# A change to a kernel

A Trainium2 kernel in raw Bass. Each change is traced through the code before it is run; then its result is given, and at the end why.

## The inputs

From the reference program:

~~~python
D_MODEL = 1024
BATCH = 1
SEQ = 1024
DEPTH = 1
CHUNK = 64
N_MEM = 256
EPS = 1e-6
GDN_HEADS = 4
GDN_DK = 128
GDN_DV = 128
CONV_K = 4
DSA_HEADS = 8
DSA_HD = 64
IDX_HEADS = 16
IDX_HD = 64
TOPK_MAX = 256
XA_HEADS = 4
XA_HD = 128
D_FF = ((8 * D_MODEL + 3 * 256 - 1) // (3 * 256)) * 256
GDN_KEY_DIM = GDN_HEADS * GDN_DK
GDN_VAL_DIM = GDN_HEADS * GDN_DV
GDN_CONV_CH = 2 * GDN_KEY_DIM + GDN_VAL_DIM
DSA_DIM = DSA_HEADS * DSA_HD
IDX_Q_DIM = IDX_HEADS * IDX_HD
IN_SPLITS = (GDN_CONV_CH, GDN_VAL_DIM, GDN_HEADS, GDN_HEADS,
             DSA_DIM, DSA_DIM, DSA_DIM, IDX_Q_DIM, IDX_HD, IDX_HEADS)
D_IN = GDN_CONV_CH + GDN_VAL_DIM + 2 * GDN_HEADS + 3 * DSA_DIM + IDX_Q_DIM + IDX_HD + IDX_HEADS
D_MIX = GDN_VAL_DIM + DSA_DIM
XA_DIM = XA_HEADS * XA_HD
kernel_name = "hybrid_gdn_dsa_memxattn_block"
_drawn_inputs = setup_inputs
def setup_inputs(seed: int = 0) -> dict:
    key = jax.random.key(seed)
    ks = jax.random.split(key, 24)
    f32 = jnp.float32
    def dense(k, fan_in, fan_out):
        return jax.random.normal(k, (DEPTH, fan_in, fan_out), f32) * fan_in ** -0.5
    def gain(k, n):
        return 1.0 + 0.02 * jax.random.normal(k, (DEPTH, n), f32)
    x = jax.random.normal(ks[0], (BATCH, SEQ, D_MODEL), f32)
    mem = jax.random.normal(ks[1], (BATCH, N_MEM, D_MODEL), f32)
    dt = jnp.exp(jax.random.uniform(ks[6], (DEPTH, GDN_HEADS), f32, np.log(1e-3), np.log(1e-1)))
    return {
        "x": x,
        "mem": mem,
        "g_mix": gain(ks[2], D_MODEL),
        "w_in": dense(ks[3], D_MODEL, D_IN),
        "conv_w": jax.random.normal(ks[4], (DEPTH, CONV_K, GDN_CONV_CH), f32) * CONV_K ** -0.5,
        "a_log": jnp.log(jax.random.uniform(ks[5], (DEPTH, GDN_HEADS), f32, 1.0, 16.0)),
        "dt_bias": dt + jnp.log(-jnp.expm1(-dt)),
        "g_gdn_out": gain(ks[7], GDN_DV),
        "g_q_dsa": gain(ks[8], DSA_HD),
        "g_k_dsa": gain(ks[9], DSA_HD),
        "w_out": dense(ks[10], D_MIX, D_MODEL),
        "g_xattn": gain(ks[11], D_MODEL),
        "g_mem": gain(ks[12], D_MODEL),
        "w_xq": dense(ks[13], D_MODEL, XA_DIM),
        "w_xkv": dense(ks[14], D_MODEL, 2 * XA_DIM),
        "g_xq": gain(ks[15], XA_HD),
        "g_xk": gain(ks[16], XA_HD),
        "w_xo": dense(ks[17], XA_DIM, D_MODEL),
        "g_ffn": gain(ks[18], D_MODEL),
        "w_gu": dense(ks[19], D_MODEL, 2 * D_FF),
        "w_down": dense(ks[20], D_FF, D_MODEL),
    }
def setup_inputs(seed=0):
    import zlib
    import numpy as np
    out = dict(_drawn_inputs(seed))
    spreads = {}
    factors = {'g_gdn_out': 6.555,
     'g_q_dsa': 8.0,
     'g_k_dsa': 8.0,
     'g_xattn': 8.0,
     'g_mem': 8.0,
     'g_xq': 8.0,
     'g_xk': 8.0,
     'g_ffn': 4.264}
    for name, (base, spread) in spreads.items():
        noise = np.random.default_rng([zlib.crc32(name.encode()), seed]).standard_normal(out[name].shape)
        drawn = base * np.exp(spread * noise) if base else spread * noise
        out[name] = __import__('jax').numpy.asarray(drawn.astype(out[name].dtype))
    for name, factor in factors.items():
        out[name] = (out[name] * factor).astype(out[name].dtype)
    return out
~~~

## The kernel

This version passes the check below. Parts that the changes do not touch are left out, as marked.

~~~python
from contextlib import ExitStack
import concourse.bass as bass
from concourse import mybir
F32 = mybir.dt.float32
F32R = mybir.dt.float32r
ALU = mybir.AluOpType
ACT = mybir.ActivationFunctionType
AX = mybir.AxisListType.X
P = 128
SEQ, D, N_MEM = 1024, 1024, 256
CHUNK = 64
KT = D // P
TT = SEQ // P
BANK = 512
HALVES = SEQ // BANK
EPS = 1e-6
GH, GD = 4, 128
SH, SD = 8, 64
IH = 16
TOPK = 256
XH = 4
D_FF = 2816
KB = 1024
BIG = 1e30
TAKEN = -3e38
N_SMALL = 88
C_QKV, C_Z, C_B, C_DQ, C_DK, C_DV, C_IQ, C_IK = 0, 1536, 2048, 2056, 2568, 3080, 3592, 4616
EOFF = [P * t * (t + 1) // 2 for t in range(TT + 1)]
PAIRS = [(7, 2), (6, 3), (5, 4)]
ROUNDS = TOPK // 8
FFG = D_FF // 256
RING = 3
class Steps:
    def __init__(self, sem, names):
        self.sem, self.names, self.n = sem, list(names), 0
        self.at = {x: i + 1 for i, x in enumerate(self.names)}
    def value(self, name, rnd=0):
        return rnd * len(self.names) + self.at[name]
    def mark(self, ins, name, rnd=0):
        self.n += 1
        assert self.n == self.value(name, rnd), (name, rnd, self.n)
        ins.then_inc(self.sem, 1)
        return ins
    def wait(self, eng, name, rnd=0):
        eng.wait_ge(self.sem, self.value(name, rnd))
def chunks(n):
    return [(c, min(BANK, n - c)) for c in range(0, n, BANK)]
def build_layer(nc, x, mem, g_mix, w_in, conv_w, a_log, dt_bias, g_gdn_out, g_q_dsa, g_k_dsa, w_out,
                g_xattn, g_mem, w_xq, w_xkv, g_xq, g_xk, w_xo, g_ffn, w_gu, w_down, out):
    ctx = ExitStack()
    with ctx:
        base = (nc.sbuf_base + 63) // 64 * 64
        def at(name, shape, kb, dt=F32):
            return nc.alloc_sbuf_tensor_at(name, shape, dt, offset=base + int(kb * KB))
        def sem(name):
            return ctx.enter_context(nc.semaphore(name))
        def steps(name, names):
            return Steps(sem(name), names)
        ps = ctx.enter_context(nc.psum_tensor("ps", [P, 8, BANK], F32))
        z_dram = nc.dram_tensor("z_spill", (GH, P, SEQ), F32, kind="Internal").ap()
        kv_dram = nc.dram_tensor("kv_spill", (P, 2 * 4 * N_MEM), F32, kind="Internal").ap()
        d_dram = nc.dram_tensor("dsa_spill", (12, P, SEQ), F32, kind="Internal").ap()
        cur = [0.0]
        def small(name, cols):
            t = at(name, [P, cols], cur[0])
            cur[0] += (cols * 4 + 31) // 32 * 32 / KB
            return t
# ... lines 68 to 94 left out
        sm8 = small("sm8", 64)
# ... lines 96 to 98 left out
        WR = at("WR", [P, RING, 1024], 20)
        WS = at("WS", [P, RING, 2, 1024], 32, F32R)
        HS = at("HS", [P, 2, KT, SEQ], 56, F32R)
        X = at("X", [P, TT, D], 120)
# ... lines 103 to 109 left out
        QKV = at("QKV", [P, 12, SEQ], 120)
# ... lines 111 to 126 left out
        S = at("S", [P, 2, BANK], 116)
# ... lines 128 to 135 left out
        yB = at("yB", [P, 4, SEQ], 152)
        vtok = at("vtok", [P, TT, BANK], 56)
        L = at("L", [P, 3, 2, SEQ], 72)
        PT = at("PT", [P, 2, 2, SEQ], 116)
        KW = at("KW", [P, 2, 1024], 168)
        M0 = at("M0", [P, 2, D], 176)
        MT = at("MT", [P, KT, N_MEM], 184)
# ... lines 143 to 152 left out
        AS = at("AS", [P, 2, 2, SEQ], 168, F32R)
# ... lines 154 to 158 left out
        def cols_of(w, c, n=P):
            return w[:, bass.ds(c, n)].rearrange("(k p) c -> p k c", p=P)
        units = ["small"]
        units += [cols_of(w_in0, C_IQ + a * P) for a in range(8)]
        N_QKV = len(units)
        units += [cols_of(w_in0, C_QKV + a * P) for a in range(12)]
        N_Z = len(units)
        units += [cols_of(w_in0, C_Z + a * P) for a in range(4)]
        units += [cols_of(w_in0, C_DQ + a * P) for a in range(12)]
        N_OUT = len(units)
        units += [w_out0[k * P:(k + 1) * P, :] for k in range(8)]
        N_KV = len(units)
        units += [cols_of(w_xq0, a * P) for a in range(4)]
        N_XO = len(units)
        units += [w_xo0[k * P:(k + 1) * P, :] for k in range(4)]
        N_FF = len(units)
        PER = 6
# ... lines 176 to 184 left out
        UPS_FF, PAIRS_FF = len(ups), len(pairs)
# ... lines 186 to 202 left out
        def meet(i, eng):
            meetings[i] += 1
            eng.drain().then_inc(met, 1)
            eng.wait_ge(met, 3 * meetings[i])
        a_chain, d_chain, p_chain = sem("act_chain"), sem("dve_chain"), sem("pool_chain")
        linked = {"a": 0, "d": 0, "p": 0}
        def link(key, eng, chain, ins):
            linked[key] += 1
            ins.then_inc(chain, 1)
            eng.wait_ge(chain, linked[key])
        class Norm:
            def __init__(self, tag, X, n, dst, ready, nb=4):
                self.X, self.n, self.dst, self.ready, self.nb = X, n, dst, ready, nb
                self.ss, self.sd, self.rs, self.xn, self.tr, self.hi, self.lo = (
                    sem(f"{tag}_{x}") for x in ("ss", "sd", "rs", "xn", "tr", "hi", "lo"))
            def bank(self, t, j):
                return 2 * (t % self.nb) + j
        def dst_of(m, part, t, j):
            return m.dst[:, part, 4 * j:4 * j + 4, t * P:(t + 1) * P]
        def blocks(bank):
            return ps[:, bank, :].rearrange("p (k c) -> p k c", c=P)
        def norm_act(act, m, after=None):
            def evac(t):
                for j in range(2):
                    act.wait_ge(m.tr, 2 * t + j + 1)
                    act.activation(dst_of(m, 0, t, j), blocks(m.bank(t, j)), ACT.Copy).then_inc(m.hi, 1)
            for t in range(m.n):
                m.ready(act, t)
# ... lines 231 to 242 left out
        def norm_dve_lo(dve, m, t):
            for j in range(2):
                dve.wait_ge(m.hi, 2 * t + j + 1)
                dve.tensor_tensor(dst_of(m, 1, t, j), blocks(m.bank(t, j)),
                                  dst_of(m, 0, t, j).bitcast(F32), ALU.subtract).then_inc(m.lo, 1)
        def norm_dve_tile(dve, m, t, g_count):
            if t == 0:
                dve.wait_ge(gB_in, 16 * g_count)
            dve.wait_ge(m.sd, t + 1)
            dve.reciprocal(rs[:, t:t + 1], sd[:, t:t + 1]).then_inc(m.rs, 1)
            dve.wait_ge(m.rs, t + 1)
            if t >= 2:
                dve.wait_ge(m.tr, 2 * (t - 1))
            dve.scalar_tensor_tensor(xn[:, t % 2, :], m.X[:, t, :], rs[:, t:t + 1], gB[:, :],
                                     ALU.mult, ALU.mult).then_inc(m.xn, 1)
            if t:
                norm_dve_lo(dve, m, t - 1)
        def norm_dve(dve, m, g_count):
            for t in range(m.n):
                norm_dve_tile(dve, m, t, g_count)
            norm_dve_lo(dve, m, m.n - 1)
        def norm_pe_tile(pe, m, t):
            pe.wait_ge(m.xn, t + 1)
            if t >= m.nb:
                pe.wait_ge(m.lo, 2 * (t + 1 - m.nb))
            for j in range(2):
                for k in range(4):
                    mm = pe.transpose(ps[:, m.bank(t, j), k * P:(k + 1) * P],
                                      xn[:, t % 2, (4 * j + k) * P:(4 * j + k + 1) * P], ident[:, :])
                mm.then_inc(m.tr, 1)
        def norm_pe(pe, m):
            for t in range(m.n):
                norm_pe_tile(pe, m, t)
# ... lines 276 to 290 left out
        def up_bank(n, half):
            return ps[:, 2 * (ups[n] % 2) + half, :]
        def down_pe(pe, slots, split, blk, lhs, ready, after=None):
            for r in range(4):
                for s in range(2):
# ... lines 296 to 299 left out
                    for q in range(4):
                        t, h = (4 * r + q) // 2, q % 2
                        if s == 0 and (r or blk is not None):
                            pe.wait_ge(down_add, (0 if blk is None else blk) + 4 * r + q - 3)
                        whi, wlo = (WS[:, slots[s], a, h * BANK:(h + 1) * BANK] for a in (0, 1))
# ... lines 305 to 313 left out
        def down_dve(dve, blk, first=False, after=None):
            for o in range(16):
                t, h = o // 2, o % 2
                dve.wait_ge(down_out, blk + o + 1)
                if not first:
                    dve.wait_ge(down_add, blk + o - 15)
                xs = X[:, t, h * BANK:(h + 1) * BANK]
                dve.tensor_tensor(xs, xs, ps[:, 4 + o % 4, :], ALU.add).then_inc(down_add, 1)
                if after and h:
                    after(t)
        small_ev = sem("small_evac")
# ... lines 325 to 330 left out
        PER_A = len(entries) // 8
        PER_J = PER_A // 2
# ... lines 333 to 345 left out
        LV = range(1, 6)
# ... lines 347 to 350 left out
        gp = steps("gdn_pe", ["k0", "k1", "v0", "v1", "GQ", "diff", "db0", "db1", "x0"]
                   + [f"{x}{s}" for s in LV for x in (("y", "zt", "z") if s < 5 else ("y", "zt"))] + ["w0", "w1"])
        gd = steps("gdn_dve", ["nk0", "kd0", "nk1", "kd1", "vb0", "vb1", "A1", "Q1", "qd0", "qd1", "TT0"]
                   + [f"{x}{s}" for s in LV for x in (("TT", "T") if s < 5 else ("TT",))])
        ga = steps("gdn_act", ["gA", "gQ", "e0", "e1"] + [f"y{s}" for s in LV] + ["w0", "w1"])
        gl = steps("gdn_pool", ["gM", "gU", "bM", "A", "Q", "X0", "T0"] + [f"X{s}" for s in LV])
        sp_, sd_ = steps("scan_pe", ["v", "s", "o"]), steps("scan_dve", ["S"])
        sa_, sl_ = steps("scan_act", ["vn", "ot"]), steps("scan_pool", ["Sl"])
        tp = steps("gpost_pe", [f"tr{i}" for i in range(TT)])
        T_ON = 6
        td = steps("gpost_dve", ["r0"] + [f"on0{h}" for h in range(4)] + ["r1"] + [f"on1{h}" for h in range(4)]
                   + [f"y{i}" for i in range(TT)])
        ta = steps("gpost_act", [f"q{t}" for t in range(T_ON)] + ["sd0"] + [f"q{t}" for t in range(T_ON, TT)] + ["sd1"])
        z_in = sem("z_in")
        qk_in = [sem(f"qk_in{i}") for i in range(3)]
        d0p = steps("d0_pe", [f"st{e}" for e in range(16)] + [f"bc{e}" for e in range(16)])
        d0a = steps("d0_act", [f"sq{e}" for e in range(16)] + ["sd"])
        d0d = steps("d0_dve", ["rs"] + [f"n{e}" for e in range(16)])
        v_tr, v_ev = sem("v_tr"), sem("v_ev")
        lg, Lw, ex, rcp, nrm = (sem("dsa_" + x) for x in ("lg", "L", "exp", "r", "norm"))
        ptr, pta, ptd, pvd, dyb = (sem("dsa_" + x) for x in ("ptr", "pt_act", "pt_dve", "pv", "y"))
        duos = [(t, a) for t in range(TT) for a in range(SH // 2)]
        pt0 = [0]
        for t, a in duos:
            pt0.append(pt0[-1] + 2 * len(chunks((t + 1) * P)))
        def pt_banks(i):
            t = duos[i][0]
            per = chunks((t + 1) * P)
            return [(pt0[i] + hp * len(per) + k, hp, c, w) for hp in range(2) for k, (c, w) in enumerate(per)]
        def pt_bank(m):
            return (4, 5, 7)[m % 3]
        def pt_free(eng, m):
            if m % 2 == 0:
                eng.wait_ge(pta, m // 2 + 1)
            else:
                eng.wait_ge(ptd, m // 2 + 1)
        hs_hi, hs_lo = sem("hs_hi"), sem("hs_lo")
        xr_in = sem("x_again")
        xkp = steps("xk_pe", ["stat", "v0", "v1", "bc0", "bc1"])
        xka = steps("xk_act", ["sq", "sd", "v0", "v1"])
        xkd = steps("xk_dve", ["rs", "n0", "n1"])
        x0p = steps("xq_pe", [f"st{u}" for u in range(4)])
        x0a = steps("xq_act", [f"sq{u}" for u in range(4)] + ["sd"])
# ... lines 394 to 400 left out
        def bc(ap, shape):
            return ap.to_broadcast(shape)
        PREP = ["in", "gq", "mask", "decay", "x0"] + [f"{x}{s}" for s in LV for x in "yz"] + ["w"]
        def half_unit(e):
            u, half = e // 2, e % 2
            return u, (kD if u < 4 else qD)[:, u % 4, half * BANK:(half + 1) * BANK], half
        DSA_PARTS = {0: ("top", 0, 0), 1: ("top", 0, 0), 2: ("on", 0, 0), 3: ("sq", 0, 8), 4: ("sq", 8, 16),
# ... lines 408 to 423 left out
        MEET_MIX, MEET_DSA = 1, 4
# ... lines 425 to 427 left out
            def load(n, view=None, split_at=None):
                if n >= RING:
                    sp.wait_ge(w_split, n + 1 - RING)
                slot = n % RING
                if n == 0:
                    for c, w, d in ((C_IK, 80, 0), (C_B, 8, 80)):
                        sp.dma_start(WR[:, 0, 0:KT * N_SMALL].rearrange("p (k c) -> p k c", c=N_SMALL)[:, :, d:d + w],
                                     cols_of(w_in0, c, w)).then_inc(landed[0], 16)
                elif N_OUT <= n < N_KV or n >= N_XO:
                    sp.dma_start(WR[:, slot, :], units[n]).then_inc(landed[slot], 16)
                else:
                    sp.dma_start(WR[:, slot, :].rearrange("p (k c) -> p k c", c=P), units[n]).then_inc(landed[slot], 16)
            xv = x[0].rearrange("(t p) d -> p t d", p=P)
            def load_kv(a):
                if a >= 2:
                    sp.wait_ge(kv_done, a - 1)
                sp.dma_start(KW[:, a % 2, :].rearrange("p (k c) -> p k c", c=P),
                             cols_of(w_xkv0, a * P)).then_inc(kw_in[a % 2], 16)
# ... lines 446 to 507 left out
        def _(pool):
            def step(ins):
                link("p", pool, p_chain, ins)
            def select(tile, pattern, base_, cm, op=ALU.is_ge, fill=0.0):
                step(pool.affine_select(out=tile, in_=tile, pattern=pattern, compare_op=op, fill=fill,
                                        base=base_, channel_multiplier=cm))
# ... lines 514 to 524 left out
            def split(n_split, slot, land, free, cols):
                pool.wait_ge(landed[slot], land)
                if free is not None:
                    pool.wait_ge(free[0], free[1])
                hi, lo, w = WS[:, slot, 0, 0:cols], WS[:, slot, 1, 0:cols], WR[:, slot, 0:cols]
                pool.tensor_tensor(hi, w, bc(zero1[:, 0:1], [P, cols]), ALU.add).then_inc(w_hi, 1)
                pool.wait_ge(w_hi, n_split + 1)
                pool.tensor_tensor(lo, w, hi.bitcast(F32), ALU.subtract).then_inc(w_split, 1)
            def split_of(n):
                free = None
                if n >= RING:
                    kind, count = freed[n - RING]
                    free = (unit_done, count) if kind == "up" else (down_out, 16 * count)
                split(n, n % RING, landed_at[n], free, KT * N_SMALL if n == 0 else 1024)
# ... lines 539 to 564 left out
            def v8(ap):
                return ap.rearrange("p (u c) -> p u c", c=CHUNK)
            def mask_of(m):
                return bc(m.unsqueeze(1), [P, 8, CHUNK])
            def prep(b, part):
                B = b % 2
# ... lines 571 to 602 left out
            def scan_s(c):
                if c + 1 == SEQ // CHUNK:
                    return
                l0 = 32 * ((c + 1) % 2) + 4 * ((c + 1) // 2)
                sd_.wait(pool, "S", c)
                sl_.mark(pool.tensor_tensor(Sl[:, :].rearrange("p (h c) -> p h c", c=P),
                                            S[:, (c + 1) % 2, :].rearrange("p (h c) -> p h c", c=P),
                                            bc(lastb[:, l0:l0 + 4].unsqueeze(2), [P, 4, P]), ALU.mult), "Sl", c)
            gdn_order(prep, lambda c: None, scan_s, lambda part, e0, e1: None)
            for i, (t, a) in enumerate(duos):
                for hp in range(2):
                    j = 2 * i + hp
                    pool.wait_ge(rcp, j + 1)
                    p = L[:, i % 3, hp, 0:(t + 1) * P]
                    pool.tensor_tensor(p, p, bc(sm8[:, 16 + j % 8:17 + j % 8], [P, (t + 1) * P]), ALU.mult).then_inc(nrm, 1)
            for n in range(N_OUT + RING, N_FF):
                split_of(n)
# ... lines 620 to 631 left out
        def tap(u, k):
            return cols_t[:, k * 12 + u:k * 12 + u + 1]
        gO, gK, gXQ, gXK, gXKQ = (cols_t[:, c:c + 1] for c in (48, 50, 54, 52, 55))
        def wcol(c0, n):
            return wba[:, :].rearrange("p (t c) -> p t c", c=24)[:, :, c0:c0 + n]
        def th(t, c0=0):
            return t[:, c0:c0 + 32].rearrange("p (t h) -> p t h", h=4)
        def rows_of(c):
            r0 = CHUNK * (c % 2)
            return c // 4, slice(r0, r0 + CHUNK), r0, 4 * ((c % 4) // 2)
        @block.tensor
        def _(pe):
# ... lines 644 to 695 left out
                def dots(i):
                    e = a * PER_A + i
                    _, j, t, c, w = entries[e]
                    if e >= 4:
                        pe.wait_ge(relu_out, e - 3)
                    for part in range(2):
                        mm = pe.matmul(ps[:, 4 + e % 4, 0:w], qI[:, a % 2, j, t * P:(t + 1) * P],
                                       kI[:, part, c:c + w], start=(part == 0), stop=(part == 1))
                    mm.then_inc(dots_out, 1)
                steps_k = HALVES * KT - 1
                def between(i):
                    for j in range(i * PER_A // steps_k, (i + 1) * PER_A // steps_k):
                        dots(j)
# ... lines 709 to 739 left out
            def per_unit(b, fn):
                for ul in range(8):
                    for par in range(2):
                        r = slice(CHUNK * par, CHUNK * par + CHUNK)
                        mm = fn(ul, par, r)
                return mm
            def prep(b, part):
                B = b % 2
# ... lines 748 to 759 left out
                    def gq(bank, src):
                        def fn(ul, par, r):
                            c0 = (2 * b + ul // 4) * P + par * CHUNK
                            c = slice(c0, c0 + CHUNK)
                            return pe.matmul(ps[r, bank, ul * CHUNK:(ul + 1) * CHUNK], QKV[:, 4 + ul % 4, c],
                                             QKV[:, src + ul % 4, c], start=True, stop=True)
                        return fn
# ... lines 767 to 787 left out
                    def tri(bank, lhs, rhs):
                        return per_unit(b, lambda ul, par, r: pe.matmul(
                            ps[r, bank, ul * CHUNK:(ul + 1) * CHUNK], lhs[r, ul * CHUNK:(ul + 1) * CHUNK],
                            rhs[r, ul * CHUNK:(ul + 1) * CHUNK], start=True, stop=True))
# ... lines 792 to 812 left out
            def scan_v(c):
                b, r, r0, u0 = rows_of(c)
                B = b % 2
# ... lines 816 to 838 left out
            def scan_s(c):
                b, r, r0, u0 = rows_of(c)
                B = b % 2
# ... lines 842 to 846 left out
                for h in range(4):
                    mm = pe.matmul(ps[r, 5, h * P:(h + 1) * P], QKm[r, B, (u0 + h) * CHUNK:(u0 + h + 1) * CHUNK],
                                   vn[r, h * P:(h + 1) * P], start=(c == 0 and h == 0), stop=(h == 3),
                                   skip_group_check=True)
                sp_.mark(mm, "o", c)
            def dsa(part, e0, e1):
                for e in range(e0, e1):
# ... lines 854 to 861 left out
                    elif part == "bc":
# ... lines 863 to 865 left out
                        for q in range(4):
                            c = 2 * (u * TT + half * 4 + q)
                            for j in range(2):
                                mm = pe.matmul(ps[SD * j:SD * (j + 1), e % 4, q * P:(q + 1) * P],
                                               bc(rs[:, c + j:c + j + 1], [P, SD]), ident[:, :], start=True, stop=True)
                        d0p.mark(mm, f"bc{e}")
            gdn_order(prep, scan_v, scan_s, dsa)
# ... lines 873 to 887 left out
            meet(0, pe)
            def logits(i):
                t, a = duos[i]
                if i:
                    pe.wait_ge(Lw, 2 * i)
                per = chunks((t + 1) * P)
                for k, (c, w) in enumerate(per):
                    for hp in range(2):
                        r = slice(SD * hp, SD * (hp + 1))
                        mm = pe.matmul(ps[:, 2 * hp + k, 0:w], qD[r, a, t * P:(t + 1) * P], kD[r, a, c:c + w],
                                       start=True, stop=True)
                        if k == len(per) - 1:
                            mm.then_inc(lg, 1)
            def probs_tr(i):
                for m, hp, c, w in pt_banks(i):
                    pe.wait_ge(nrm, 2 * i + hp + 1)
                    if m >= 3:
                        pt_free(pe, m - 3)
                    for q in range(w // P):
                        mm = pe.transpose(ps[:, pt_bank(m), q * P:(q + 1) * P],
                                          L[:, i % 3, hp, c + q * P:c + (q + 1) * P], ident[:, :])
                    mm.then_inc(ptr, 1)
            def values(i):
                t, a = duos[i]
                for m in (pt0[i + 1] - 2, pt0[i + 1] - 1):
                    pt_free(pe, m)
                if a == 0 and t:
                    pe.wait_ge(dyb, t)
                for k in range(t + 1):
                    for hp in range(2):
                        h = 2 * a + hp
                        mm = pe.matmul(ps[SD * hp:SD * (hp + 1), 6, a * P:(a + 1) * P], vtok[:, k, h * SD:(h + 1) * SD],
                                       PT[:, i % 2, hp, k * P:(k + 1) * P], start=(k == 0), stop=(k == t))
                mm.then_inc(pvd, 1)
            N = len(duos)
            logits(0)
            for i in range(N):
                if i + 1 < N:
                    logits(i + 1)
                probs_tr(i)
                if i:
                    values(i - 1)
            values(N - 1)
            meet(0, pe)
            def norm_beside(m):
                def after(r):
                    for t in ((), (0,), (1, 2), (3, 4))[r]:
                        norm_pe_tile(pe, m, t)
                return after
            def norm_after(m):
                for t in range(5, TT):
                    norm_pe_tile(pe, m, t)
                pe.wait_ge(m.lo, 2 * TT)
            for p in range(4):
                n = N_OUT + 2 * p
                down_pe(pe, [n % RING, (n + 1) % RING], n + 2, 16 * p if p else None,
                        lambda s, t: [HS[:, a, 2 * p + s, t * P:(t + 1) * P] for a in (0, 1)],
                        lambda s, half: pe.wait_ge(hs_lo, 2 * p + s + 1), norm_beside(norm2) if p == 3 else None)
            norm_after(norm2)
            def xq_sums(u):
                x0a.wait(pe, f"sq{u}")
                for t in range(TT):
                    mm = pe.matmul(ps[:, 4, u * TT + t:u * TT + t + 1], sqx[:, u, t * P:(t + 1) * P],
                                   ones1[:, 0:1], start=True, stop=True)
                x0p.mark(mm, f"st{u}")
# ... lines 953 to 958 left out
            def xlogits(t):
                if t >= 2:
                    pe.wait_ge(xex, 4 * (t - 1))
                for h in range(4):
                    b0 = 2 * (t % 2) + h // 2
                    mm = pe.matmul(ps[:, b0, (h % 2) * N_MEM:(h % 2 + 1) * N_MEM], qX[:, h, t * P:(t + 1) * P],
                                   kvX[:, 0, h * N_MEM:(h + 1) * N_MEM], start=True, stop=True)
                mm.then_inc(xlg, 1)
# ... lines 967 to 1021 left out
        def _(act):
            def clink(ins):
                link("a", act, a_chain, ins)
# ... lines 1025 to 1031 left out
            def mem_act(t):
                if t == 0:
                    for i in range(4):
                        act.wait_ge(nm_tr, i + 1)
                        act.activation(MT[:, 4 * (i % 2):4 * (i % 2) + 4, (i // 2) * P:(i // 2 + 1) * P], blocks(4 + i),
                                       ACT.Copy).then_inc(nm_ev, 1)
                if t >= 2:
                    kv_act(t - 2)
            def kv_act(a):
                act.wait_ge(kv_done, a + 1)
                act.activation((kr if a < 4 else vr)[:, a % 4, :], ps[:, 4 + a % 4, 0:N_MEM], ACT.Copy).then_inc(kv_ev, 1)
            norm_act(act, norm1, mem_act)
            kv_act(6)
# ... lines 1045 to 1060 left out
            def queries(a):
                act.wait_ge(unit_done, a + 2)
                if a >= 2:
                    act.wait_ge(dots_out, (a - 1) * PER_A)
                for half in range(HALVES):
                    for j in range(2):
                        r = slice(SD * j, SD * j + SD)
                        ins = act.activation(qI[r, a % 2, j, half * BANK:(half + 1) * BANK],
                                             up_bank(a + 1, half)[r, :], ACT.Copy)
                    ins.then_inc(qi_hi, 1)
            queries(0)
            act.wait_ge(wba_tr, 1)
            w4 = ps[:, 4, 0:TT * 24].rearrange("p (t c) -> p t c", c=24)
            act.activation(wcol(0, IH), w4[:, :, 0:IH], ACT.Copy, scale=IH ** -0.5 * SD ** -0.5).then_inc(wba_ev, 1)
            act.activation(wcol(IH, 8), w4[:, :, IH:24], ACT.Copy).then_inc(wba_ev, 1)
            act.wait_ge(cols_ev, 1)
            act.activation(cols_t[:, 0:53], ps[:, 5, 0:53], ACT.Copy)
            for h in range(SH):
                r = slice(SD * (h % 2), SD * (h % 2 + 1))
                act.activation(cols_t[r, 56 + h // 2:57 + h // 2], ps[r, 5, 49:50], ACT.Copy, scale=SD ** -0.5 * 2.0 ** (h + 1))
            act.activation(cols_t[:, 54:55], ps[:, 5, 51:52], ACT.Copy, scale=GD ** -0.5).then_inc(cols_sb, 1)
            for a in range(8):
                if a + 1 < 8:
# ... lines 1084 to 1090 left out
            def silu_of(u):
                act.wait_ge(conv_ev, u + 1)
                act.activation(QKV[:, u, :], cacc[:, u % 2, :], ACT.Silu).then_inc(silu_ev, 1)
            act.wait_ge(acc_out, len(entries))
            act.wait_ge(kv_out, 16)
            for u in range(12):
# ... lines 1097 to 1100 left out
                act.activation(raw[:, u % 2, 3:3 + BANK], up_bank(n, 0), ACT.Copy)
                act.activation(raw[:, u % 2, 3 + BANK:3 + SEQ], up_bank(n, 1), ACT.Copy).then_inc(up_freed, 1)
                if u == 1:
                    g0a.mark(act.activation(th(beta), wcol(16, 4), ACT.Sigmoid), "beta")
# ... lines 1105 to 1139 left out
            def prep(b, part):
                B = b % 2
# ... lines 1142 to 1152 left out
                elif part[0] == "y":
                    gp.wait(act, part, b)
                    ga.mark(act.activation(Ym[:, :], ps[:, 0, :], ACT.Copy), part, b)
                elif part == "w":
                    if b >= 2:
                        sp_.wait(act, "o", 4 * (b - 1) - 1)
                    for j in range(2):
                        gp.wait(act, f"w{j}", b)
                        ga.mark(act.activation(wTt[:, B, j * BANK:(j + 1) * BANK], ps[:, 2 + j, :], ACT.Copy),
                                f"w{j}", b)
            def squares(t):
                sa_.wait(act, "ot", 2 * t + 1)
                if t:
                    ta.wait(act, f"q{t - 1}")
                for h in range(4):
                    ins = act.activation(gB[:, h * P:(h + 1) * P], QKV[:, h, t * P:(t + 1) * P], ACT.Square,
                                         accum_out=ss[:, 4 * t + h:4 * t + h + 1])
                ta.mark(ins, f"q{t}")
            def o_rms(i, t0, t1):
                ta.wait(act, f"q{t1 - 1}")
                ta.mark(act.activation(gtmp[:, 4 * t0:4 * t1], ss[:, 4 * t0:4 * t1], ACT.Sqrt, bias=eps_t[:, 0:1],
                                       scale=1.0 / GD), f"sd{i}")
            def dsa(part, e0, e1):
# ... lines 1176 to 1185 left out
                elif part == "sd":
                    d0p.wait(act, "st15")
                    d0a.mark(act.activation(sd[:, 0:128], ps[:, 7, 0:128], ACT.Sqrt, bias=eps_t[:, 0:1],
                                            scale=1.0 / SD), "sd")
            def scan_v(c):
                r = rows_of(c)[1]
                sp_.wait(act, "v", c)
                sa_.mark(act.activation(vn[r, :], ps[r, 4, :], ACT.Copy), "vn", c)
                if c and c % 2 == 0:
                    squares(c // 2 - 1)
            def scan_s(c):
                r, t = rows_of(c)[1], c // 2
                sp_.wait(act, "o", c)
                if c % 4 == 0:
                    gd.wait(act, "qd1", c // 4)
                sa_.mark(act.activation(QKV[r, 0:4, t * P:(t + 1) * P],
                                        ps[r, 5, :].rearrange("p (h c) -> p h c", c=P), ACT.Copy), "ot", c)
            gdn_order(prep, scan_v, scan_s, dsa)
            squares(TT - 1)
            o_rms(1, T_ON, TT)
            meet(1, act)
            for t in range(TT):
                act.wait_ge(v_tr, t + 1)
                act.activation(vtok[:, t, :], ps[:, 6 + t % 2, :], ACT.Copy).then_inc(v_ev, 1)
            meet(1, act)
            def exp_of(i, hp):
                t = duos[i][0]
                j, n = 2 * i + hp, (t + 1) * P
                act.wait_ge(Lw, j + 1)
                p = L[:, i % 3, hp, 0:n]
                act.activation(p, p, ACT.Exp, bias=sm8[:, j % 8:j % 8 + 1], scale=-1.0,
                               accum_out=sm8[:, 8 + j % 8:9 + j % 8]).then_inc(ex, 1)
            def pt_act(i, hp):
                for m, own, c, w in pt_banks(i):
                    if own == hp and m % 2 == 0:
                        act.wait_ge(ptr, m + 1)
                        if i >= 2:
                            act.wait_ge(pvd, i - 1)
                        act.activation(PT[:, i % 2, hp, c:c + w], ps[:, pt_bank(m), 0:w], ACT.Copy).then_inc(pta, 1)
            def y_tile(t):
                act.wait_ge(pvd, 4 * (t + 1))
                act.activation(yB[:, :, t * P:(t + 1) * P], blocks(6), ACT.Copy).then_inc(dyb, 1)
            N = len(duos)
            for i in range(N):
                for hp in range(2):
                    if i:
                        pt_act(i - 1, hp)
                    exp_of(i, hp)
                if i >= 3 and duos[i - 3][1] == 3:
                    y_tile(duos[i - 3][0])
            for hp in range(2):
                pt_act(N - 1, hp)
            y_tile(TT - 1)
            meet(1, act)
            for k in range(KT):
                src = yA[:, k, :] if k < 4 else yB[:, k - 4, :]
                act.activation(HS[:, 0, k, :], src, ACT.Copy).then_inc(hs_hi, 1)
            norm_act(act, norm2)
            for u in range(4):
                n = N_KV + u
                act.wait_ge(unit_done, ups[n] + 1)
                act.activation(qX[:, u, 0:BANK], up_bank(n, 0), ACT.Copy)
                act.activation(qX[:, u, BANK:SEQ], up_bank(n, 1), ACT.Copy).then_inc(up_freed, 1)
                act.wait_ge(up_freed, ups[n] + 1)
                x0a.mark(act.activation(sqx[:, u, :], qX[:, u, :], ACT.Square), f"sq{u}")
            x0p.wait(act, "st3")
            x0a.mark(act.activation(sd[:, 0:32], ps[:, 4, 0:32], ACT.Sqrt, bias=eps_t[:, 0:1], scale=1.0 / GD), "sd")
            def xprobs(t):
                act.wait_ge(xmx, t + 1)
                if t >= 2:
                    act.wait_ge(xptr, 2 * (t - 1))
                for h in range(4):
                    act.activation(Pb[:, t % 2, h * N_MEM:(h + 1) * N_MEM],
                                   ps[:, 2 * (t % 2) + h // 2, (h % 2) * N_MEM:(h % 2 + 1) * N_MEM], ACT.Exp,
                                   scale=rs[:, h * TT + t:h * TT + t + 1],
                                   bias=sm8[:, 4 * (t % 2) + h:4 * (t % 2) + h + 1],
                                   accum_out=sm8[:, 8 + 4 * (t % 2) + h:9 + 4 * (t % 2) + h]).then_inc(xex, 1)
            xprobs(0)
            for t in range(TT):
# ... lines 1265 to 1268 left out
                for j in range(2):
                    act.wait_ge(xptr, 2 * t + j + 1)
                    act.activation(PTx[:, 2 * j:2 * j + 2, :, (t % 4) * P:(t % 4 + 1) * P],
                                   ps[:, 4 + j, :].rearrange("p (h m c) -> p h m c", h=2, c=P), ACT.Copy).then_inc(xpte, 1)
                if t % 4 == 3:
                    for h in range(4):
                        i = t - 3 + h
                        act.wait_ge(xo_, i + 1)
                        act.activation(HS[:, 0, h, (t // 4) * BANK:(t // 4 + 1) * BANK], ps[:, 6 + i % 2, :],
                                       ACT.Copy).then_inc(xohi, 1)
            norm_act(act, norm3)
            for s in (f_sil, f_hi):
                act.sem_inc(s, 1)
            with act.Fori(0, FFG) as g:
                for f in range(2):
                    act.wait_ge(f_prod, g * 4 + (2 * f + 1))
                    for half in range(HALVES):
                        c = slice(half * BANK, (half + 1) * BANK)
                        act.wait_ge(f_half, g * 8 + (4 * f + half + 2))
                        act.activation(sil[:, c], ps[:, half, :], ACT.Silu).then_inc(f_sil, 1)
                    act.wait_ge(down_out, g * 16 + 16 * PAIRS_FF)
                    for half in range(HALVES):
                        c = slice(half * BANK, (half + 1) * BANK)
                        act.wait_ge(f_prod, g * 4 + (2 * f + half + 2))
                        act.activation(AS[:, f, 0, c], prod[:, c], ACT.Copy).then_inc(f_hi, 1)
        @block.vector
        def _(dve):
            def clink(ins):
                link("d", dve, d_chain, ins)
            dve.wait_ge(gM_in, 16)
            for t in range(2):
                dve.wait_ge(nm_sd, t + 1)
                dve.reciprocal(rs[:, 64 + t:65 + t], sd[:, 64 + t:65 + t]).then_inc(nm_rs, 1)
                dve.wait_ge(nm_rs, t + 1)
                dve.scalar_tensor_tensor(xn[:, t, :], M0[:, t, :], rs[:, 64 + t:65 + t], gM[:, :],
# ... lines 1304 to 1306 left out
            for half in range(HALVES):
                dve.wait_ge(small_ev, half + 1)
                c = slice(half * BANK, (half + 1) * BANK)
                for r in (0, SD):
                    ins = dve.tensor_tensor(kI[r:r + SD, 1, c], ps[0:SD, half, :], kI[0:SD, 0, c].bitcast(F32),
                                            ALU.subtract)
            ins.then_inc(up_freed, 1)
            def queries_lo(a):
                for half in range(HALVES):
                    c = slice(half * BANK, (half + 1) * BANK)
                    dve.wait_ge(qi_hi, 2 * a + half + 1)
                    for j in range(2):
                        r, o = slice(SD * j, SD * j + SD), slice(SD * (1 - j), SD * (2 - j))
                        ins = dve.tensor_tensor(qI[o, a % 2, j, c], up_bank(a + 1, half)[r, :],
                                                qI[r, a % 2, j, c].bitcast(F32), ALU.subtract)
                ins.then_inc(qi_lo, 1)
                dve.wait_ge(qi_lo, a + 1)
                dve.sem_inc(up_freed, 1)
# ... lines 1325 to 1352 left out
            def top_rounds(count):
                for i in range(taken[0], min(taken[0] + count, len(PAIRS) * ROUNDS)):
                    ts = PAIRS[i // ROUNDS]
                    for k, t in enumerate(ts):
                        if i:
                            dve.wait_ge(topk, 4 * i - 1 + k)
                        dve.max(top8[:, 8 * k:8 * k + 8], score[:, EOFF[t]:EOFF[t + 1]]).then_inc(topk, 1)
                    for k, t in enumerate(ts):
                        dve.wait_ge(topk, 4 * i + 1 + k)
                        s = score[:, EOFF[t]:EOFF[t + 1]]
                        dve.match_replace(s, top8[:, 8 * k:8 * k + 8], s, TAKEN).then_inc(topk, 1)
                    taken[0] = i + 1
# ... lines 1365 to 1388 left out
            def unit_norms(e0):
                for e in range(e0, e0 + 4):
                    u, c = e // 2, slice((e % 2) * BANK, (e % 2 + 1) * BANK)
                    g0p.wait(dve, f"bc{e}")
                    g0d.mark(dve.tensor_tensor(QKV[:, u, c], QKV[:, u, c], ps[:, 4 + e % 4, :], ALU.mult), f"n{e}")
# ... lines 1394 to 1410 left out
            def v4(t, c0=0):
                return t[:, c0:c0 + 4 * P].rearrange("p (h c) -> p h c", c=P)
            def v8(ap):
                return ap.rearrange("p (u c) -> p u c", c=CHUNK)
            def prep(b, part):
                B = b % 2
# ... lines 1417 to 1466 left out
            def scan_v(c):
                pass
            def scan_s(c):
                sp_.wait(dve, "s", c)
                new = S[:, (c + 1) % 2, :]
                if c:
                    sl_.wait(dve, "Sl", c - 1)
                    sd_.mark(dve.tensor_tensor(new, Sl[:, :], ps[:, 6, :], ALU.add), "S", c)
                else:
                    sd_.mark(dve.tensor_copy(new, ps[:, 6, :]), "S", c)
            def scale_o(i, t0, t1):
                ta.wait(dve, f"sd{i}")
                td.mark(dve.reciprocal(gtmp[:, 32 + 4 * t0:32 + 4 * t1], gtmp[:, 4 * t0:4 * t1]), f"r{i}")
                td.wait(dve, f"r{i}")
                ro = gtmp[:, 32 + 4 * t0:32 + 4 * t1].rearrange("p (t h) -> p t h", h=4)
                for h in range(4):
                    o = QKV[:, h, t0 * P:t1 * P].rearrange("p (t c) -> p t c", c=P)
                    td.mark(dve.tensor_tensor(o, o, bc(ro[:, :, h:h + 1], [P, t1 - t0, P]), ALU.mult), f"on{i}{h}")
            def logit_bias(t):
                s = score[:, EOFF[t]:EOFF[t + 1]]
                nd = negdist[:, (TT - 1 - t) * P:SEQ]
                if (t + 1) * P <= TOPK:
                    clink(dve.tensor_copy(s, nd))
                else:
                    clink(dve.tensor_scalar(s, s, TAKEN, -BIG, ALU.is_gt, ALU.mult))
                    clink(dve.tensor_tensor(s, s, nd, ALU.add))
            def dsa(part, e0, e1):
# ... lines 1494 to 1501 left out
                elif part == "sd":
                    d0a.wait(dve, "sd")
                    d0d.mark(dve.reciprocal(rs[:, :], sd[:, :]), "rs")
                elif part == "bc":
                    for e in range(e0, e1):
# ... lines 1507 to 1515 left out
            for t in range(TT):
                tp.wait(dve, f"tr{t}")
                td.mark(dve.scalar_tensor_tensor(yA[:, :, t * P:(t + 1) * P], blocks(t % 4), gO,
                                                 zS[:, :, t * P:(t + 1) * P], ALU.mult, ALU.mult), f"y{t}")
            meet(2, dve)
            def logits_of(i, hp):
                t, a = duos[i]
                j, n, h = 2 * i + hp, (t + 1) * P, 2 * a + hp
                dve.wait_ge(lg, j + 1)
                if i >= 3:
                    dve.wait_ge(ptr, pt0[i - 2])
                if j >= 8:
                    dve.wait_ge(ex, j - 7)
                dve.tensor_tensor_reduce(L[:, i % 3, hp, 0:n], score[:, EOFF[t]:EOFF[t + 1]],
                                         psf[:, 2 * hp * BANK:2 * hp * BANK + n], -2.0 ** -(h + 1), -TAKEN,
                                         ALU.add, ALU.min, sm8[:, j % 8:j % 8 + 1]).then_inc(Lw, 1)
            def pt_dve(i, hp):
                for m, own, c, w in pt_banks(i):
                    if own == hp and m % 2 == 1:
                        dve.wait_ge(ptr, m + 1)
                        if i >= 2:
                            dve.wait_ge(pvd, i - 1)
                        dve.tensor_copy(PT[:, i % 2, hp, c:c + w], ps[:, pt_bank(m), 0:w]).then_inc(ptd, 1)
            N = len(duos)
            for i in range(N):
                for hp in range(2):
                    logits_of(i, hp)
                    if i:
                        pt_dve(i - 1, hp)
                for j in (2 * i, 2 * i + 1):
                    dve.wait_ge(ex, j + 1)
                    if j >= 8:
                        dve.wait_ge(nrm, j - 7)
                    dve.reciprocal(sm8[:, 16 + j % 8:17 + j % 8], sm8[:, 8 + j % 8:9 + j % 8]).then_inc(rcp, 1)
            for hp in range(2):
                pt_dve(N - 1, hp)
            meet(2, dve)
            def norm_beside(m, g_count):
                def after(t):
                    if t >= 2:
                        norm_dve_tile(dve, m, t - 2, g_count)
                return after
            def norm_after(m, g_count):
                for t in (TT - 2, TT - 1):
                    norm_dve_tile(dve, m, t, g_count)
                norm_dve_lo(dve, m, TT - 1)
            for k in range(KT):
                src = yA[:, k, :] if k < 4 else yB[:, k - 4, :]
                dve.wait_ge(hs_hi, k + 1)
                dve.tensor_tensor(HS[:, 1, k, :], src, HS[:, 0, k, :].bitcast(F32), ALU.subtract).then_inc(hs_lo, 1)
            dve.wait_ge(xr_in, 16)
            for p in range(4):
                down_dve(dve, 16 * p, first=(p == 0), after=norm_beside(norm2, 2) if p == 3 else None)
            norm_after(norm2, 2)
            x0a.wait(dve, "sd")
            x0d.mark(dve.reciprocal(rs[:, 0:32], sd[:, 0:32]), "rs")
            x0d.wait(dve, "rs")
            def xmax(t):
                dve.wait_ge(xlg, t + 1)
                if t >= 2:
                    dve.wait_ge(xex, 4 * (t - 1))
                raw_max = sm8[:, 32 + 4 * (t % 2):36 + 4 * (t % 2)]
                dve.tensor_reduce(raw_max, psf[:, 2 * (t % 2) * BANK:2 * (t % 2 + 1) * BANK].rearrange(
                    "p (h c) -> p h c", c=N_MEM), AX, ALU.max, negate=True).then_inc(x_max, 1)
                dve.wait_ge(x_max, t + 1)
                dve.tensor_tensor(sm8[:, 4 * (t % 2):4 * (t % 2) + 4], raw_max,
                                  rs[:, 0:32].rearrange("p (h t) -> p t h", t=TT)[:, t, :], ALU.mult).then_inc(xmx, 1)
            xmax(0)
            for t in range(TT):
# ... lines 1585 to 1587 left out
                if t:
                    dve.wait_ge(xpn, t)
                dve.reciprocal(sm8[:, 24:28], sm8[:, 8 + 4 * (t % 2):12 + 4 * (t % 2)]).then_inc(xr, 1)
                dve.wait_ge(xr, t + 1)
                pv = Pb[:, t % 2, :].rearrange("p (h c) -> p h c", c=N_MEM)
                dve.tensor_tensor(pv, pv, bc(sm8[:, 24:28].unsqueeze(2), [P, 4, N_MEM]), ALU.mult).then_inc(xpn, 1)
                if t % 4 == 3:
                    for h in range(4):
                        i = t - 3 + h
                        c = slice((t // 4) * BANK, (t // 4 + 1) * BANK)
                        dve.wait_ge(xohi, i + 1)
                        dve.tensor_tensor(HS[:, 1, h, c], ps[:, 6 + i % 2, :], HS[:, 0, h, c].bitcast(F32),
# ... lines 1600 to 1605 left out
            with dve.Fori(0, FFG) as g:
                for f in range(2):
                    dve.wait_ge(f_hi, g * 4 + (2 * f + 1))
                    dve.wait_ge(f_lo, g * 4 + (2 * f + 1))
                    for half in range(HALVES):
                        c = slice(half * BANK, (half + 1) * BANK)
                        dve.wait_ge(f_half, g * 8 + (4 * f + half + 4))
                        dve.wait_ge(f_sil, g * 4 + (2 * f + half + 2))
# ... lines 1614 to 1618 left out
_INS = ["x", "mem", "g_mix", "w_in", "conv_w", "a_log", "dt_bias", "g_gdn_out", "g_q_dsa", "g_k_dsa", "w_out",
        "g_xattn", "g_mem", "w_xq", "w_xkv", "g_xq", "g_xk", "w_xo", "g_ffn", "w_gu", "w_down"]
def kernel(**inputs):
# ... lines 1622 to 1626 left out
    for name in _INS:
        a = np.ascontiguousarray(inputs[name])
        arrays[f"in_{name}"] = a
        args.append(nc.dram_tensor(f"in_{name}", a.shape, mybir.dt.from_np(a.dtype), kind="ExternalInput").ap())
    out = nc.dram_tensor("out_0", (1, SEQ, D), F32, kind="ExternalOutput").ap()
# ... lines 1632 to 1635 left out
~~~

## The check

Each version is built for the chip and then run in the instruction-level simulator with its race detector on. The run must end, and the outputs must be finite and agree with the reference within bounds. A version can fail by a data race, a semaphore race, a deadlock, NaN or inf, wrong values, a read of memory that it has not written, or a refusal by the build. The simulator fills memory that was never written with NaN and refuses most reads of bytes that still belong to an earlier tile. The race detector takes semaphore waits and drains, with what follows from them, as order. Queue order serves between TensorE's matmuls and transposes, except in the row-tile case below; on another engine it does not order a compute instruction's write after an earlier compute instruction's read, whatever the distance. It also counts as data races, when nothing orders them, two engines on one PSUM bank and 32-partition quadrant, reads included; two matmuls from different row tiles of one tiling mode into one bank and quadrant; and two Pool instructions in which different Q7 cores both read or both write the same 16 partitions, the cores being counted from each operand's start partition. A wait on an engine's compute instruction covers its earlier compute instructions. Most reads of SBUF or PSUM bytes last written under another tensor's name are refused, padding included.

## Change 1, to the kernel above

~~~diff
--- before.py
+++ after.py
@@ -369,7 +369,7 @@
         v_tr, v_ev = sem("v_tr"), sem("v_ev")
         lg, Lw, ex, rcp, nrm = (sem("dsa_" + x) for x in ("lg", "L", "exp", "r", "norm"))
         ptr, pta, ptd, pvd, dyb = (sem("dsa_" + x) for x in ("ptr", "pt_act", "pt_dve", "pv", "y"))
-        duos = [(t, a) for t in range(TT) for a in range(SH // 2)]
+        duos = [(t, a) for q in range(TT // 2) for a in range(SH // 2) for t in (q, TT - 1 - q)]
         pt0 = [0]
         for t, a in duos:
             pt0.append(pt0[-1] + 2 * len(chunks((t + 1) * P)))
@@ -911,19 +911,21 @@
                 t, a = duos[i]
                 for m in (pt0[i + 1] - 2, pt0[i + 1] - 1):
                     pt_free(pe, m)
-                if a == 0 and t:
-                    pe.wait_ge(dyb, t)
+                if i % 4 == 0 and i:
+                    pe.wait_ge(dyb, i // 4)
+                y = slice((i % 4) * P, (i % 4 + 1) * P)
                 for k in range(t + 1):
                     for hp in range(2):
                         h = 2 * a + hp
-                        mm = pe.matmul(ps[SD * hp:SD * (hp + 1), 6, a * P:(a + 1) * P], vtok[:, k, h * SD:(h + 1) * SD],
+                        mm = pe.matmul(ps[SD * hp:SD * (hp + 1), 6, y], vtok[:, k, h * SD:(h + 1) * SD],
                                        PT[:, i % 2, hp, k * P:(k + 1) * P], start=(k == 0), stop=(k == t))
                 mm.then_inc(pvd, 1)
             N = len(duos)
             logits(0)
+            logits(1)
             for i in range(N):
-                if i + 1 < N:
-                    logits(i + 1)
+                if i + 2 < N:
+                    logits(i + 2)
                 probs_tr(i)
                 if i:
                     values(i - 1)
@@ -1222,20 +1224,20 @@
                         if i >= 2:
                             act.wait_ge(pvd, i - 1)
                         act.activation(PT[:, i % 2, hp, c:c + w], ps[:, pt_bank(m), 0:w], ACT.Copy).then_inc(pta, 1)
-            def y_tile(t):
-                act.wait_ge(pvd, 4 * (t + 1))
-                act.activation(yB[:, :, t * P:(t + 1) * P], blocks(6), ACT.Copy).then_inc(dyb, 1)
+            def y_of(g):
+                q, a = duos[4 * g]
+                act.wait_ge(pvd, 4 * g + 4)
+                act.activation(yB[:, a:a + 2, :].rearrange("p a (t c) -> p a t c", c=P)[:, :, q:TT - q:TT - 1 - 2 * q, :],
+                               ps[:, 6, :].rearrange("p (a t c) -> p a t c", a=2, c=P), ACT.Copy).then_inc(dyb, 1)
             N = len(duos)
-            for i in range(N):
+            for i in range(N + 3):
                 for hp in range(2):
-                    if i:
-                        pt_act(i - 1, hp)
-                    exp_of(i, hp)
-                if i >= 3 and duos[i - 3][1] == 3:
-                    y_tile(duos[i - 3][0])
-            for hp in range(2):
-                pt_act(N - 1, hp)
-            y_tile(TT - 1)
+                    if 2 <= i < N + 2:
+                        pt_act(i - 2, hp)
+                    if i < N:
+                        exp_of(i, hp)
+                if i >= 6 and i % 4 == 2:
+                    y_of(i // 4 - 1)
             meet(1, act)
             for k in range(KT):
                 src = yA[:, k, :] if k < 4 else yB[:, k - 4, :]
@@ -1536,19 +1538,21 @@
                         if i >= 2:
                             dve.wait_ge(pvd, i - 1)
                         dve.tensor_copy(PT[:, i % 2, hp, c:c + w], ps[:, pt_bank(m), 0:w]).then_inc(ptd, 1)
+            def inverse(j):
+                dve.wait_ge(ex, j + 1)
+                if j >= 8:
+                    dve.wait_ge(nrm, j - 7)
+                dve.reciprocal(sm8[:, 16 + j % 8:17 + j % 8], sm8[:, 8 + j % 8:9 + j % 8]).then_inc(rcp, 1)
             N = len(duos)
-            for i in range(N):
+            for i in range(N + 2):
+                if i < N:
+                    for hp in range(2):
+                        logits_of(i, hp)
                 for hp in range(2):
-                    logits_of(i, hp)
-                    if i:
-                        pt_dve(i - 1, hp)
-                for j in (2 * i, 2 * i + 1):
-                    dve.wait_ge(ex, j + 1)
-                    if j >= 8:
-                        dve.wait_ge(nrm, j - 7)
-                    dve.reciprocal(sm8[:, 16 + j % 8:17 + j % 8], sm8[:, 8 + j % 8:9 + j % 8]).then_inc(rcp, 1)
-            for hp in range(2):
-                pt_dve(N - 1, hp)
+                    if i >= 2:
+                        pt_dve(i - 2, hp)
+                    if i < N:
+                        inverse(2 * i + hp)
             meet(2, dve)
             def norm_beside(m, g_count):
                 def after(t):
~~~

### Trace

1. The diff, hunk by hunk.
   - `duos`: the order goes from t-major to q, then a, then `t in (q, TT - 1 - q)`. This reindexes `pt0`, the L, PT and sm8 slots, and banks 4, 5, 7.
   - PE `values`: bank 6 columns become `(i % 4) * P`, and the `dyb` wait moves to `i % 4 == 0`.
   - PE loop: logits now lead by two duos (banks 0-3, `lg`, `Lw`).
   - ACT: `y_tile` becomes `y_of(g)` with a stepped destination in `yB`. Evacuation of PT lags by two, and the loop runs to N+3.
   - DVE: both `logits_of` calls go first, `pt_dve` lags by two, and `inverse` replaces the inline reciprocal. The loop runs to N+2.

2. Duo list and bank counts. For q=0: i=0 (0,0), 1 (7,0), 2 (0,1), 3 (7,1), 4 (0,2), 5 (7,2), 6 (0,3), 7 (7,3). The last group (q=3) ends at i=31 with (4,3). Every (t,a) appears once, so N=32.
   Even i has t≤3, one chunk and 2 banks. Odd i has t≥4, two chunks and 4 banks. Thus pt0 = 0, 2, 6, 8, 12, ..., always even. Does the even/odd split between `pta` and `ptd` still count correctly? ACT takes even m in ascending order and DVE takes odd m, so `m // 2 + 1` is the exact ordinal on each. It holds.

3. `values` and `y_of` layout. Group g holds i=4g..4g+3, which are (q,a), (7-q,a), (q,a+1), (7-q,a+1) in column blocks 0..3. `"p (a t c) -> p a t c", a=2` reads them as [a, t]. The destination slice `q:TT - q:TT - 1 - 2 * q` gives 0:8:7 → 0,7; 1:7:5 → 1,6; 2:6:3 → 2,5; 3:5:1 → 3,4. Each has two entries, matching t=q and 7-q. `q, a = duos[4 * g]` gives t=q and a in {0,2}.
   Both operands are [128,2,2,128] with partition in dim 0, an SBUF fp32 write and a PSUM read within one bank, by ScalarE. That is legal. All 8 groups cover 4 a × 8 t of `yB`, so nothing stays unwritten.

4. Does `start=(k == 0)` damage the other column blocks of bank 6? The Trainium skill's PSUM page says such a matmul clears written-bits over the bank for the quadrants it touches, but not the data. Earlier blocks are complete, and hp 0 and 1 use partitions 0-63 and 64-127, which are different quadrants. Nothing still accumulating loses its bits.

5. Bank 6 handover. `values(4)` waits `dyb` ≥ 1; `y_of(0)` raises it after `pvd` ≥ 4. `values(28)` waits 7. ACT calls `y_of` at i=6, 10, ..., 34, giving g = 0..7, and range(N+3) ends at 34. The last waits `pvd` ≥ 32, which is N. PE writes and ACT reads of bank 6 are ordered both ways. The earlier use by the `vtok` copies ends before `meet(1, act)`.

6. Banks 0-3. `logits(i)` waits `Lw` ≥ 2i, which means both reductions of i-1. hp 0 stays in banks 0/1 and hp 1 in 2/3, so the row tiles never share a bank. `logits_of(i,0)` may read 0/1 while PE finishes bank 3, which is another bank. The extra lead adds no second live copy because `logits(1)` still waits `Lw` ≥ 2.

7. Slots of L. `logits_of(i)` waits `ptr` ≥ pt0[i-2], covering duos 0..i-3, the previous owners of slot i%3. Example: i=3 waits pt0[1]=2, which is duo 0. Those transposes waited on `nrm`, so the Pool multiply is covered too. Three live duos fit three slots.

8. sm8 columns. The minimum in `j%8` is rewritten after `ex` ≥ j-7. The sums at `8+j%8` are rewritten by the exponent j, which waits `Lw` ≥ j+1. `inverse(j-8)` belongs to duo i-4, four DVE iterations before `logits_of(i)`, so that wait covers its read. The reciprocal column waits `nrm` ≥ j-7. Is `inverse`'s own input landed? It waits `ex` ≥ j+1. Closed.

9. PT slots. `pt_act(i)` and `pt_dve(i)` wait `pvd` ≥ i-1, so `values(i-2)` has finished with slot i%2. `values(i)` waits on the duo's last two m, one even and one odd; cumulative counts cover all four on an odd duo. Writers cover 0..(t+1)·128, exactly what k=0..t reads.

10. Could the lags deadlock? Take PE trip i.
   - `logits(i+2)` needs DVE `logits_of(i+1)`, whose `lg` came from PE trip i-1 and whose `ptr` needs duo i-2, already transposed. DVE trip i before it needs `ptr` of i-2, `pvd` ≥ i-3, and `ex` of duo i. ACT supplies that in its trip i, after `pt_act(i-2)`, whose `ptr` and `pvd` come from PE trips up to i-2.
   - `probs_tr(i)` on an odd duo: the fourth bank b+3 waits b, the duo's own first bank, evacuated by ACT at the head of its trip i+2. Before that ACT needs trip i+1: `exp_of(i+1)`, with logits already issued, and `pt_act(i-1)`. The other banks wait on duos i-2 and i-1, evacuated by trip i+1.
   - `values(i-1)` needs the evacuation of i-1 in ACT and DVE trips i+1; these need nothing from PE later than `logits(i+1)` and `probs_tr(i-1)`.

11. Add `y_of` to that graph. At the end of ACT trip 6 it waits for `values(3)`, in PE trip 4 after `probs_tr(4)`. Duo 4 has two banks, waiting on duo 3 only, evacuated in trips 5. PE trip 5 has `probs_tr(5)`, whose fourth bank needs `pt_act(5,0)` in ACT trip 7, after `y_of(0)`, which is already satisfiable. Then `values(4)` takes `dyb` = 1. The same phase repeats every four trips: `y_of(3)` at trip 18 needs `values(15)` in PE trip 16, an even duo. No cycle.

12. Drain of the loops. PE issues its last logits at i=29 (duo 31). DVE trips 32 and 33 evacuate duos 30 and 31; ACT does the same, then `y_of(7)` at 34. Pool normalises j=0..63 in unchanged order. All reach the final meets.

13. Does starting t=7 at i=1 need data not ready? The score preparation is absent from the printed attention loop, and that loop follows `meet(2, dve)`. `vtok` is filled for all t before the ACT meet. Exactly where `logit_bias` is called lies in left-out lines (`dsa` or nearby), but the DVE loop holds no such call, so it comes earlier on that engine.

14. Weighing. The riskiest new access is the bank 6 evacuation into stepped `yB` tiles. Its order is closed by `pe.wait_ge(dyb, i // 4)` with `act.wait_ge(pvd, 4 * g + 4)`, and its placement by the slices in step 3. The remaining doubt is how the builder takes a stepped slice whose span is not a multiple of the step. The forecast is a pass.

Verdict before the run: it passes the check (chance of passing: 90 in 100).

### Result

The version passed the check. It also gave the right result on a Trainium2 chip.

## Why change 1 passed

A near version failed with a data race:

~~~text
PsumBankConflict: PSUM bank conflict (core 0): DVE READ(ps) and the earlier PE WRITE(ps) both use PSUM bank 6, partitions 0-31, and nothing orders them: the earlier instruction is PE instruction #4378 and engine DVE is only synchronized with PE instructions through #4359.
Prior Instruction I-6075 :  PE Matmult out=[dt.float32@ps_set+3328:[[4096, 64], [1, 128]]] in=[dt.float32@PT_119_set+768:[[4096, 128], [1, 128]], dt.float32@vtok_117_set+3200:[[4096, 128], [1, 64]]] start_tensor_calc=False stop_tensor_calc=False tile_size=(128, 64) tile_position=(0, 0) 
[cut]
~~~

From that version to this one (the hunks that bear on the fault; one other is left out):

~~~diff
--- before.py
+++ after.py
@@ -912,6 +912,6 @@
                 for m in (pt0[i + 1] - 2, pt0[i + 1] - 1):
                     pt_free(pe, m)
-                if i >= 4:
-                    pe.wait_ge(dyb, i - 3)
+                if i % 4 == 0 and i:
+                    pe.wait_ge(dyb, i // 4)
                 y = slice((i % 4) * P, (i % 4 + 1) * P)
                 for k in range(t + 1):
@@ -1225,11 +1225,18 @@
                             act.wait_ge(pvd, i - 1)
                         act.activation(PT[:, i % 2, hp, c:c + w], ps[:, pt_bank(m), 0:w], ACT.Copy).then_inc(pta, 1)
+            def y_of(g):
+                q, a = duos[4 * g]
+                act.wait_ge(pvd, 4 * g + 4)
+                act.activation(yB[:, a:a + 2, :].rearrange("p a (t c) -> p a t c", c=P)[:, :, q:TT - q:TT - 1 - 2 * q, :],
+                               ps[:, 6, :].rearrange("p (a t c) -> p a t c", a=2, c=P), ACT.Copy).then_inc(dyb, 1)
             N = len(duos)
-            for i in range(N + 2):
+            for i in range(N + 3):
                 for hp in range(2):
-                    if i >= 2:
+                    if 2 <= i < N + 2:
                         pt_act(i - 2, hp)
                     if i < N:
                         exp_of(i, hp)
+                if i >= 6 and i % 4 == 2:
+                    y_of(i // 4 - 1)
             meet(1, act)
             for k in range(KT):
@@ -1537,20 +1544,14 @@
                     dve.wait_ge(nrm, j - 7)
                 dve.reciprocal(sm8[:, 16 + j % 8:17 + j % 8], sm8[:, 8 + j % 8:9 + j % 8]).then_inc(rcp, 1)
-            def y_of(i):
-                t, a = duos[i]
-                dve.wait_ge(pvd, i + 1)
-                dve.tensor_copy(yB[:, a, t * P:(t + 1) * P], ps[:, 6, (i % 4) * P:(i % 4 + 1) * P]).then_inc(dyb, 1)
             N = len(duos)
-            for i in range(N + 4):
+            for i in range(N + 2):
                 if i < N:
                     for hp in range(2):
                         logits_of(i, hp)
                 for hp in range(2):
-                    if 2 <= i < N + 2:
+                    if i >= 2:
                         pt_dve(i - 2, hp)
                     if i < N:
                         inverse(2 * i + hp)
-                if i >= 4:
-                    y_of(i - 4)
             meet(2, dve)
             def norm_beside(m, g_count):
~~~

The easiest break is bank 6, which PE fills with four duos before another engine empties it. Two engines may not use one bank and 32-partition quadrant without order, even on disjoint columns. The Trainium skill's PSUM page states that rule, and the message reports a breach of it.

Here `act.wait_ge(pvd, 4 * g + 4)` delays the read until all four blocks are written. `pe.wait_ge(dyb, i // 4)` under `i % 4 == 0` stops PE from starting the next four before that read ends.

The near version copied each duo on DVE after `dve.wait_ge(pvd, i + 1)`, while PE's `dyb` wait `i - 3` began only at `i >= 4`. That protected the reused column block, not the bank. The message's write, `ps_set+3328`, is 6·512+256: column block 2. With `PT` offset 768 and `vtok` offset 3200 (k=6, head 2), neither first nor last of its sum, it belongs to duo (7,1), whose index in that version is 2 modulo 4; that version's duo order is not printed. The DVE read is likely the copy of a duo shortly before it; the message does not name it.

Two further places hold. The lag of two closes no wait cycle, since `values(i - 1)` needs evacuations that depend on nothing from PE later than `logits(i+1)` and `probs_tr(i-1)`. The stepped `yB` slice selects exactly tiles q and 7−q.

The trace in hindsight. The forecast was right. Step 5 decided it: with `pvd` ≥ 4g+4 before the read and `dyb` ≥ i // 4 before the next group, PE and ACT alternate on the whole of bank 6. Steps 10 and 11 close the deadlock risk. Recounted: `pt0` 0, 2, 6, 8, 12; g = i // 4 − 1 from 0 at i=6 to 7 at i=34; slices 0:8:7, 1:7:5, 2:6:3, 3:5:1. Step 13 rested partly on left-out lines, for where `logit_bias` is called. The pass settles that, and step 14's doubt about how the builder takes the stepped slice.

To carry over. When a PSUM bank collects several results in separate columns and a change moves or regroups their evacuation, check that the waits order writer and reader over the whole bank and quadrant, in both directions, not only over the column block being reused.
